# A change to a kernel

A Trainium2 kernel in raw Bass. Each change is traced through the code before it is run; then its result is given, and at the end why.

## The inputs

From the reference program:

~~~python
D_MODEL = 1024
BATCH = 1
SEQ = 256
DEPTH = 1
DEC_BATCH = 8
DEC_SEQ = 1
PAST_LEN = 2048
PAGE_SIZE = 128
N_MIXERS = 2
SSD_EXPAND = 2
SSD_INNER = SSD_EXPAND * D_MODEL
SSD_HEAD_DIM = 64
SSD_HEADS = SSD_INNER // SSD_HEAD_DIM
SSD_GROUPS = 8
SSD_HPG = SSD_HEADS // SSD_GROUPS
SSD_STATE = 128
SSD_CONV = 4
SSD_CHUNK = 128
SSD_GN = SSD_GROUPS * SSD_STATE
SSD_CONV_DIM = SSD_INNER + 2 * SSD_GN
SSD_IN_DIM = SSD_INNER + SSD_CONV_DIM + SSD_HEADS
SC_WIDTH = 3
N_EXPERTS = 32
TOP_K = 4
D_EXPERT = D_MODEL
SWIGLU_LIMIT = 7.0
SWIGLU_ALPHA = 1.702
EPS = 1e-5
kernel_name = 'hybrid_ssd_shortconv_moe_adaln_step'
~~~

The reference program's inputs, by name, type and shape:

~~~text
x_prompt: float32 [1, 256, 1024]
x_sample: float32 [8, 1, 1024]
c_prompt: float32 [1, 1024]
c_sample: float32 [8, 1024]
state_ssm: float32 [8, 32, 64, 128]
state_ssm_conv: float32 [8, 3, 4096]
state_sconv: float32 [8, 2, 1024]
ada_w: float32 [1, 1024, 6144]
ada_b: float32 [1, 6144]
norm1_w: float32 [1, 1024]
norm2_w: float32 [1, 1024]
ssd_w_in: float32 [1024, 6176]
ssd_conv_w: float32 [4, 4096]
ssd_conv_b: float32 [4096]
ssd_dt_bias: float32 [32]
ssd_A_log: float32 [32]
ssd_D: float32 [32]
ssd_norm_w: float32 [2048]
ssd_w_out: float32 [2048, 1024]
sc_w_in: float32 [1024, 3072]
sc_conv_w: float32 [3, 1024]
sc_w_out: float32 [1024, 1024]
router_w: float32 [1, 1024, 32]
router_b: float32 [1, 32]
moe_w_gate_up: float32 [1, 32, 1024, 2048]
moe_b_gate_up: float32 [1, 32, 2048]
moe_w_down: float32 [1, 32, 1024, 1024]
moe_b_down: float32 [1, 32, 1024]
final_norm_w: float32 [1024]
~~~

## The kernel

This version passes the check below. Parts that the changes do not touch are left out, as marked.

~~~python
from contextlib import ExitStack
import concourse.bass as bass
from concourse import mybir
F32 = mybir.dt.float32
I32 = mybir.dt.int32
U32 = mybir.dt.uint32
ALU = mybir.AluOpType
ACT = mybir.ActivationFunctionType
AX = mybir.AxisListType
P = 128
D = 1024
KT = D // P
NP = 256
NS = 8
NT = NP + NS
ROWS = (128, 128, NS)
INNER = 2 * D
HEADS, HD = 32, 64
GROUPS, HPG, STATE = 8, 4, 128
CONV = 4
XC = INNER // P
GC = GROUPS
NCH = XC + 2 * GC
CDIM = NCH * P
CH = 128
NSLOT = 5
NE = 32
TOPK = 4
CAP = 64
MAXPASS = -(-NT // CAP)
LIMIT = 7.0
ALPHA = 1.702
EPS = 1e-5
SEQR = 3 + NP + 4 * NS
SEQC = SEQR - 3
ADA, WIN = "ada", "win"
UNITS = [(ADA, 0), (ADA, 1), (WIN, 4096), (ADA, 2), (WIN, 5120), (ADA, 3), (WIN, 2048), (ADA, 4), (WIN, 3072),
         (ADA, 5), (WIN, 1024), (WIN, 0)]
CHUNKS = []
for _u, (_kind, _col) in enumerate(UNITS):
    if _kind == WIN:
        for _j in ((4, 5, 6, 7, 0, 1, 2, 3) if _col == D else range(8)):
            _c = _col // P + _j
            CHUNKS.append((_u, _j, "z", _c) if _c < XC else (_u, _j, "c", _c - XC))
NCONV = NCH
UNIT_A = [u for u, (k, _) in enumerate(UNITS) if k == ADA]
def build(nc, io):
    with ExitStack() as ctx:
        def sb(name, shape, dt=F32):
            return ctx.enter_context(nc.sbuf_tensor(name, shape, dt))
        def sem(name):
            return ctx.enter_context(nc.semaphore(name))
        mod_d = nc.dram_tensor("mod_d", (9, 4, D), F32, kind="Internal").ap()
        dd_d = nc.dram_tensor("dd_d", (HEADS, 2, NS), F32, kind="Internal").ap()
        acs_d = nc.dram_tensor("acs_d", (HEADS, 2, CH), F32, kind="Internal").ap()
        bc_d = nc.dram_tensor("bc_d", (P, P), F32, kind="Internal").ap()
        BIG = sb("BIG", [P, 24, D])
        XBr = sb("XBr", [P, NCH * NT])
        XT = sb("XT", [P, 3, D])
        SZr = sb("SZr", [P, XC * NT])
        U = sb("U", [P, 10496])
        def cut(base, a, n, **kw):
            v = base[:, a:a + n]
            if kw:
                (k, m), = kw.items()
                v = v.rearrange(f"p ({k} x) -> p {k} x", **{k: m})
            return v
        W = [BIG[:, 8 * i:8 * i + 8, :] for i in range(3)]
        XB = XBr[:, :].rearrange("p (c t) -> p c t", t=NT)
        SZ = SZr[:, :].rearrange("p (c t) -> p c t", t=NT)
        xn = cut(XBr, 0, 3072, t=3)
        CR = XBr[0:9, 3072:4096]
        junk = cut(XBr, 4096, 1024)
        AB = cut(SZr, 0, 1536, u=6)
        MS = cut(SZr, 1536, 1536, u=6)
        dtt = [SZr[0:HEADS, 3072 + i * NT:3072 + (i + 1) * NT] for i in range(4)]
        h1T = cut(U, 0, KT * NT, k=KT)
        RW = cut(U, 2112, 4 * SEQR, k=4)
        HT = cut(U, 3276, NCH * 24, c=NCH)
        CV = cut(U, 4044, 3 * SEQC, k=3)
        HI = U[0:24, 4908:4908 + CDIM]
        BCb = [U[:, 7980:7980 + 2048].rearrange("p (j n) -> p j n", n=P),
               U[:, 2112:2112 + 2048].rearrange("p (j n) -> p j n", n=P)]
        TT = sb("TT", [P, 4, 11, 8])
# ... lines 85 to 91 left out
        bcT = U[:, 10156:10284]
        acsT = dtt[2][:, 0:2 * CH].rearrange("p (c l) -> p c l", c=2)
        cw = sb("cw", [P, P])
        pv = sb("pv", [P, 56])
        m1 = sb("m1", [P, 2, KT, 9])
        scT = sb("scT", [P, KT, 32])
        WDT = sb("WDT", [P, KT, 32])
        DDc = WDT[:, :, :].rearrange("p k h -> p (k h)").rearrange("p (c q s) -> p c q s", c=XC, q=2)
        dd = sb("dd", [HEADS, 2, NS])
        dtok = sb("dtok", [P, 4, 32])
        acst = sb("acst", [P, 2, 32])
        dcy = sb("dcy", [P, 2, 32])
        dec1 = sb("dec1", [P, 32])
        Dbc = sb("Dbc", [P, 32])
# ... lines 106 to 111 left out
        BF = BIG[:, :, :].rearrange("p a b -> p (a b)")
        bcA = [BF[:, o:o + 4096].rearrange("p (h l) -> p h l", h=HEADS) for o in (0, 8192)]
        prevT = BF[:, 4096:6144]
        LT = [bcA[0][:, HPG * i:HPG * i + HPG, :] for i in range(GROUPS)]
# ... lines 116 to 119 left out
        SR = [v.rearrange("p (c n) -> p c n", n=P) for v in
              (U[:, 4908:5932], U[:, 5932:6956], U[:, 6956:7980], BF[:, 4096:5120], BF[:, 5120:6144])]
        TLs = U[0:88, 4160:4672].rearrange("p (u f) -> p u f", u=4)
        CTs = [U[:, 9248 + 512 * i:9760 + 512 * i].rearrange("p (r l) -> p r l", r=4) for i in range(2)]
        CBm = [BF[:, 6144 + 128 * i:6272 + 128 * i] for i in range(2)]
        sq = [U[:, 8192 + 528 * i:8720 + 528 * i].rearrange("p (r l) -> p r l", r=2) for i in range(2)]
        gnr = BF[0:GROUPS, 14336:14336 + NT]
        gsel = BF[0:GROUPS, 14848:15872].rearrange("p (g l) -> p g l", g=GROUPS)
        onecol = sb("onecol", [P, 2 * GROUPS - 1])
        MB = U[:, 0:8192].rearrange("p (q u f) -> p q u f", q=2, u=4)
# ... lines 130 to 133 left out
        BR = XBr[:, 6144:8192]
        h2T = XBr[:, 3072:5184].rearrange("p (k t) -> p k t", k=KT)
        BD = U[:, 4096:5120]
# ... lines 137 to 141 left out
        G = [U[:, 2048 + 192 * i:2240 + 192 * i].rearrange("p (t j) -> p t j", t=3) for i in range(2)]
        o = 8192
        def small(n):
            nonlocal o
            o += n
            return U[:, o - n:o]
        Gw = small(384).rearrange("p (t d j) -> p t d j", t=3, d=2)
        SwT = small(3 * P)
# ... lines 150 to 166 left out
        PSB = [ctx.enter_context(nc.psum_tensor(f"PS{i}", [P, 512], F32)) for i in range(6)]
        PGU = ctx.enter_context(nc.psum_tensor("PGU", [P, 2, 512], F32))
        PS = [PGU[:, 0, :], PGU[:, 1, :]] + [b[:, :] for b in PSB]
# ... lines 170 to 173 left out
        s_scaled item_done samp_ok
        xtok_ps xtok_ok st_act diag_ok cb_ps lt_ok exp_ok mt_ok ce_ok cts_ok y_ps y_ok st_ps st_ok dcy_ok xdec_ok lastx
        hf_ps hf_ok s_hf sq_ok gn_ps gn_rt gn_rc gn_bc gn_ok pool_set ss_ok rt3_ok wo_ps h2_ok h2T_ps h2T_ok lg_ps rt_m rt_e rt_p rt_k pos_ps np_ok
        moe_ready ld_half
        gu_used gath_ps sc_ps actT_ps hgT_ps swT_ps dn_used d_bs d_guf d_G d_g d_act d_add d_t d_gw a_actT
        a_sig a_hg a_hgT a_swT a_o y_done s_out s_y ch_dve ch_act ch_pool""".split()
        S = {n: sem(n) for n in names}
# ... lines 181 to 192 left out
        def gu_src(e, j):
            return gu_w[0, e, 256 * j:256 * j + 256, :] if isinstance(e, int) else \
                gu_w[0, bass.ds(e, 1), 256 * j:256 * j + 256, :].rearrange("o r f -> (o r) f")
        def dn_src(e, j):
            return dn_w[0, e, 512 * j:512 * j + 512, :] if isinstance(e, int) else \
                dn_w[0, bass.ds(e, 1), 512 * j:512 * j + 512, :].rearrange("o r f -> (o r) f")
        def used(eng, u):
            if UNITS[u][0] == ADA:
                eng.wait_ge(S["ada_ps"], UNIT_A.index(u) + 1)
            else:
                eng.wait_ge(S["chunk_ps"], max(n for n, c in enumerate(CHUNKS) if c[0] == u) + 1)
        def last_bank(t, nh):
            return PS[((6, 7), (0, 1), (3, 4))[t][nh]]
        block = ctx.enter_context(nc.Block())
        @block.sync
        def _(sp):
            def wait(name, v):
                sp.wait_ge(S[name], v)
            def small_loads():
                sp.dma_start(WDT[:], io["ssd_w_in"][:, INNER + CDIM:].rearrange("(k p) h -> p k h", p=P))\
                   .then_inc(S["ld_wdt"], 16)
                with nc.allow_non_contiguous_dma(reason="one value per head"):
                    sp.dma_start(hsc[:, 0:1], io["ssd_dt_bias"].rearrange("(h o) -> h o", o=1)).then_inc(S["ld_hs"], 16)
                    sp.dma_start(hsc[:, 1:2], io["ssd_A_log"].rearrange("(h o) -> h o", o=1)).then_inc(S["ld_hs"], 16)
                sp.dma_start(Dbc[:], io["ssd_D"].rearrange("(o h) -> o h", o=1).to_broadcast([P, HEADS]))\
                   .then_inc(S["ld_D"], 16)
            sp.dma_start(XBr[0:1, 3072:4096], io["c_prompt"]).then_inc(S["ld_c"], 16)
# ... lines 220 to 222 left out
            def load_bcb(s):
                if s == 0:
                    wait("s_bcd", 16)
                if s == 1:
                    wait("silu_done", NCONV)
                if s >= 2:
                    wait("item_done", 2 * (s - 1))
                src = bass.AP(tensor=bc_d.tensor, offset=s * 2048, ap=[[0, P], [1, 2048]])
                sp.dma_start(BCb[s % 2].rearrange("p j n -> p (j n)"), src).then_inc(ld_bcb[s % 2], 16)
            def load_state(j):
                s, half = divmod(j, 2)
                if j >= NSLOT:
                    sp.wait_ge(st_s[j % NSLOT], 16 * (j // NSLOT))
                sp.dma_start(SR[j % NSLOT], state_rows[s, D * half:D * half + D, :].rearrange("(c p) n -> p c n", p=P))\
                  .then_inc(ld_s[j % NSLOT], 16)
            for u, (kind, col) in enumerate(UNITS):
# ... lines 239 to 252 left out
                if kind == ADA:
                    src = io["ada_w"][0, :, col * D:(col + 1) * D]
                else:
                    src = io["ssd_w_in"][:, col:col + D]
                first = 0
# ... lines 258 to 293 left out
            sp.dma_start(MB[0:NS, 1, 0:3, :], mod_d[1:9, 0:3, :]).then_inc(S["s_mb"], 16)
            sp.dma_start(n2b, io["norm2_w"][0:1, :].to_broadcast([P, D])).then_inc(S["ld_n2"], 16)
            def load_gu(e, j):
                sp.dma_start(BIG[:, 4 * j:4 * j + 4, :].rearrange("p (k h) f -> p k (h f)", k=2),
                             gu_src(e, j).rearrange("(k p) f -> p k f", p=P)).then_inc(gu_ld[j], 16)
            def load_dn(e, j):
                sp.dma_start(BIG[:, 16 + 4 * j:20 + 4 * j, :],
                             dn_src(e, j).rearrange("(k p) f -> p k f", p=P)).then_inc(dn_ld[j], 16)
# ... lines 302 to 314 left out
            def load_expert(e, it):
                for j in range(4):
                    sp.wait_ge(S["gu_used"], it * 4 + (j - 3))
                    load_gu(e, j)
                for j in range(2):
                    sp.wait_ge(S["dn_used"], it * 2 + (j - 1))
                    load_dn(e, j)
# ... lines 322 to 326 left out
            for t in range(3):
                wait("y_done", t + 1)
                out = io["y_prompt"][0, P * t:P * t + P, :] if t < 2 else io["y_sample"][:, 0, :]
                sp.dma_start(out, XT[0:ROWS[t], t, :]).then_inc(S["s_y"], 16)
            wait("s_y", 48)
        @block.gpsimd
        def _(pool):
            g = nc.gpsimd
            def wait(name, v):
                pool.wait_ge(S[name], v)
# ... lines 337 to 360 left out
                src = bass.AP(tensor=dd_d.tensor, offset=half * 16, ap=[[0, 64], [32, 16], [1, 16]])
                g.dma_start(WDT[64 * half:64 * half + 64, :, :].rearrange("p k (a b) -> p (k a) b", a=2), src)\
                 .then_inc(S["s_ddl"], 16)
            wait("acs_ok", 1)
            g.dma_start(acs_d, acsT).then_inc(S["s_acs"], 16)
            wait("bcT_ok", 1)
            g.dma_start(bc_d, bcT).then_inc(S["s_bcd"], 16)
            wait("s_acs", 16)
            def store_state(j):
                s, half = divmod(j, 2)
                wait("item_done", j + 1)
                g.dma_start(state_out[s, D * half:D * half + D, :].rearrange("(c p) n -> p c n", p=P),
                            SR[j % NSLOT]).then_inc(st_s[j % NSLOT], 16)
            def last_sum(c):
                pool.wait_ge(ld_bc[c], 16)
                g.tensor_tensor(dcy[:, c, :], bcA[c][:, :, CH - 1], acst[:, c, :], ALU.subtract)\
                 .then_inc(S["lastx"], 1)
            def differences(q):
                c, gr = divmod(q, GROUPS)
                if q == 0:
                    wait("lastx", 1)
                if c == 1:
                    wait("y_ps", gr + 1)
                for r in range(HPG):
                    h = gr * HPG + r
                    i = g.tensor_scalar(LT[gr][:, r, :], bcA[c][:, h, :], acst[:, c, h:h + 1], 0.0,
                                        ALU.subtract, ALU.min)
                i.then_inc(S["lt_ok"], 1)
            def decayed(c):
                wait("dcy_ok", c + 1)
                for b in range(4):
                    wait("xtok_ok", 6 * c + b + 1)
                    g.tensor_tensor(xdec[c][:, 512 * b:512 * b + 512].rearrange("p (h d) -> p h d", d=HD),
                                    xdt[c][:, 512 * b:512 * b + 512].rearrange("p (h d) -> p h d", d=HD),
                                    dcy[:, c, 8 * b:8 * b + 8].unsqueeze(2).to_broadcast([P, 8, HD]), ALU.mult)\
                     .then_inc(S["xdec_ok"], 1)
            def diagonals(i):
                pool.wait_ge(st_s[1 + i], 16 * len(range(1 + i, 16, NSLOT)))
                g.tensor_tensor(diagD[i], ident[:].unsqueeze(1).to_broadcast([P, 8, P]),
                                Dcol[:, 8 * i:8 * i + 8].unsqueeze(2).to_broadcast([P, 8, P]), ALU.mult)\
                 .then_inc(S["diag_ok"], 1)
            wait("ms_ok", 6)
            for q in range(4):
                g.dma_start(mod_d[:, :, 256 * q:256 * q + 256], MS[32 * q:32 * q + 9, 2:6, :])\
                 .then_inc(S["s_mod"], 16)
            def load_acs(c):
                used(pool, 9 + c)
                src = bass.AP(tensor=acs_d.tensor, offset=c * CH, ap=[[0, P], [2 * CH, HEADS], [1, CH]])
                g.dma_start(bcA[c], src).then_inc(ld_bc[c], 16)
            load_acs(0)
            for j in range(16):
                store_state(j)
                if j == 3:
                    last_sum(0)
                if 3 <= j < 3 + GROUPS:
                    differences(j - 3)
                if j == 14:
                    load_acs(1)
                    diagonals(0)
            decayed(0)
            diagonals(1)
            last_sum(1)
            for q in range(GROUPS, 16):
                differences(q)
                if q == GROUPS + 1:
                    decayed(1)
            for r in range(NSLOT):
                pool.wait_ge(st_s[r], 16 * len(range(r, 16, NSLOT)))
            wait("y_ok", 16)
            g.memset(h2[:, 2, :], 0.0)
            g.memset(BR, 0.0).then_inc(S["ch_pool"], 1)
            wait("ch_pool", 3)
            g.dma_start(BR[0:NE, :], io["moe_b_gate_up"][0]).then_inc(S["ld_br"], 16)
            wait("gn_ps", GROUPS)
            g.dma_start(RWt[:, :, :], io["router_w"][0].rearrange("(k p) e -> p k e", p=P)).then_inc(S["ld_rt"], 16)
            g.dma_start(rb, io["router_b"][0:1, :].to_broadcast([P, NE])).then_inc(S["ld_rt"], 16)
            g.memset(posx, -1.0)
            g.memset(comb, 0.0)
            g.memset(SwT, 0.0)
            g.memset(Gw, 0.0)
            g.memset(mask, 0.0).then_inc(S["pool_set"], 1)
            wait("wo_ps", 5)
            g.tensor_copy(eye[:, 0:NE], ident[:, 0:NE])
# ... lines 444 to 446 left out
            g.memset(BD, 0.0).then_inc(S["ch_pool"], 1)
            g.dma_start(MB[:, 0, 1, :], io["final_norm_w"].rearrange("(o f) -> o f", o=1).to_broadcast([P, D]))\
             .then_inc(S["ld_fn"], 16)
            wait("ch_pool", 4)
# ... lines 451 to 458 left out
        def _(act):
            a = nc.scalar
            def wait(name, v):
                act.wait_ge(S[name], v)
            def link(ins, k=[0]):
                k[0] += 1
                ins.then_inc(S["ch_act"], 1)
                act.wait_ge(S["ch_act"], k[0])
# ... lines 467 to 473 left out
            def root(at, n, width=3):
                wait("ss_ok", n)
                a.activation(st[:, at:at + width], st[:, at:at + width], ACT.Sqrt, bias=st[:, 15:16], scale=1.0 / D)\
                 .then_inc(S["rt3_ok"], 1)
            root(0, 1)
# ... lines 479 to 486 left out
            for k in range(4):
                a.activation(h1T[:, k, 0:NP], PS[k // 2][:, 256 * (k % 2):256 * (k % 2) + 256], ACT.Identity,
                             bias=m1[:, 0, k, 0:1], scale=m1[:, 1, k, 0:1]).then_inc(S["h1_act"], 1)
            wait("ld_hs", 32)
            a.activation(hsc[:, 2:3], hsc[:, 1:2], ACT.Exp)
            wait("dt_t", 1)
            a.activation(dtt[1], dtt[1], ACT.Exp).then_inc(S["dt_e"], 1)
            wait("dt_u", 1)
            a.activation(dtt[3], dtt[2], ACT.Ln).then_inc(S["dt_l"], 1)
            wait("dt_ok", 1)
            a.activation(dd[:, 1, :], dtt[1][:, NP:NT], ACT.Exp).then_inc(S["dec_ok"], 1)
            def conv_silu(n):
                c = CHUNKS[n][3]
                wait("conv_done", n + 1)
                a.activation(XB[:, c, 0:NP], CV[:, n % 3, 0:NP], ACT.Silu, bias=pv[:, c:c + 1])
                a.activation(XB[:, c, NP:NT], CV[:, n % 3, 259:SEQC:4], ACT.Silu, bias=pv[:, c:c + 1])\
                 .then_inc(S["silu_done"], 1)
            def scale_states(j):
                s, half = divmod(j, 2)
                act.wait_ge(ld_s[j % NSLOT], 16 * (j // NSLOT + 1))
                if j == 0:
                    wait("s_ddl", 32)
                for c in range(8):
                    i = a.mul(SR[j % NSLOT][:, c, :], SR[j % NSLOT][:, c, :], DDc[:, 8 * half + c, 1, s:s + 1])
                i.then_inc(S["s_scaled"], 1)
            def token_rows(m):
                c, b = divmod(m, 6)
                wait("xtok_ps", m + 1)
                if b >= 4:
                    if m == 10:
                        act.wait_ge(st_s[0], 16 * len(range(0, 16, NSLOT)))
                    i = a.copy(Btok[c][:, 512 * (b - 4):512 * (b - 4) + 512], PS[m % 2])
                else:
                    for h in range(8 * b, 8 * b + 8):
                        i = a.mul(xdt[c][:, HD * h:HD * h + HD], PS[m % 2][:, HD * (h % 8):HD * (h % 8) + HD],
                                  dtok[:, c, h:h + 1])
                i.then_inc(S["xtok_ok"], 1)
            for n, (u, j, kind, c) in enumerate(CHUNKS):
                wait("chunk_ps", n + 1)
                ps = PS[n % 4][:, 0:NT]
                if kind == "z":
                    if n == NCONV:
                        wait("s_acs", 16)
                        wait("dtTok_ps", 1)
                    if n == NCONV + 4:
                        wait("s_mod", 64)
                    a.activation(SZ[:, c, :], ps, ACT.Silu).then_inc(S["chunk_evac"], 1)
                    if n > NCONV:
                        scale_states(n - NCONV - 1)
                    if n == NCONV + 15:
                        token_rows(0)
                        token_rows(1)
                else:
                    if n == 0:
                        wait("consts_dve", 1)
                        wait("s_out", 48)
                    if n >= 4:
                        wait("conv_done", n - 3)
                    a.copy(RW[:, n % 4, 3:3 + NP], ps[:, 0:NP])
                    a.copy(RW[:, n % 4, 262:SEQR:4], ps[:, NP:NT]).then_inc(S["chunk_evac"], 1)
                    if n >= 1:
                        conv_silu(n - 1)
                    if n == NCONV - 1:
                        conv_silu(n)
            scale_states(15)
            for m in range(2, 6):
                token_rows(m)
            def exp_differences(q):
                wait("lt_ok", q + 1)
                a.activation(LT[q % GROUPS], LT[q % GROUPS], ACT.Exp).then_inc(S["exp_ok"], 1)
            def exp_sums(gr):
                if gr >= 2:
                    wait("y_ps", GROUPS + gr - 1)
                a.activation(CTs[gr % 2], bcA[1][:, HPG * gr:HPG * gr + HPG, :], ACT.Exp).then_inc(S["ce_ok"], 1)
            def state_copy(gr):
                wait("st_ps", gr + 1)
                if gr == 0:
                    for r in (3, 4):
                        act.wait_ge(st_s[r], 16 * len(range(r, 16, NSLOT)))
                a.copy(prevT[:, 256 * gr:256 * gr + 256], PS[6 + gr % 2][:, 0:256]).then_inc(S["st_act"], 1)
            def square(gr):
                if gr == 0:
                    wait("samp_ok", 1)
                wait("y_ok", GROUPS + gr + 1)
                if gr >= 2:
                    wait("gn_ps", gr - 1)
                a.activation(sq[gr % 2], SZ[:, 2 * gr:2 * gr + 2, :], ACT.Square).then_inc(S["sq_ok"], 1)
            for c in range(2):
                wait("lastx", c + 1)
                a.activation(dcy[:, c, :], dcy[:, c, :], ACT.Exp).then_inc(S["dcy_ok"], 1)
                if c == 1:
                    link(a.activation(dec1[:], bcA[1][:, :, CH - 1], ACT.Exp))
                for gr in range(GROUPS):
                    if c == 1:
                        exp_sums(gr)
                    exp_differences(c * GROUPS + gr)
                    if c == 1 and gr >= 2:
                        square(gr - 2)
                if c == 0:
                    for gr in range(GROUPS):
                        state_copy(gr)
                        if gr < 6:
                            token_rows(6 + gr)
            for gr in (GROUPS - 2, GROUPS - 1):
                square(gr)
            wait("gn_ps", GROUPS)
            a.activation(gnr, PS[0][0:GROUPS, 0:NT], ACT.Sqrt, bias=st[0:GROUPS, 15:16], scale=1.0 / 256)\
             .then_inc(S["gn_rt"], 1)
            for b in range(4):
                wait("hf_ps", b + 1)
                a.copy(xdt[0][:, 512 * b:512 * b + 512], PS[2 + b % 2]).then_inc(S["hf_ok"], 1)
            act.wait_ge(S["hf_ok"], 4)
            act.dma_start(io["new_ssm_prompt"][0].rearrange("h p n -> (h p) n").rearrange("(c q) n -> q c n", q=P),
                          xdt[0].rearrange("p (c n) -> p c n", n=P)).then_inc(S["s_hf"], 16)
            def h2_columns(i, t):
                wait("h2T_ps", i + 1)
                R = ROWS[t]
                if t == 2:
                    ins = a.copy(h2T[:, :, NP:NT], PS[5][:, 0:64].rearrange("p (k r) -> p k r", k=KT))
                else:
                    for b in range(2):
                        ins = a.copy(h2T[:, 4 * b:4 * b + 4, 128 * t:128 * t + R],
                                     PS[(6, 0)[t] + b].rearrange("p (k r) -> p k r", k=4))
                ins.then_inc(S["h2T_ok"], 1)
            def exp_logits(i, t):
                R = ROWS[t]
                wait("rt_m", i + 1)
                a.activation(ex[0:R, 0:4], m8[0:R, 0:4], ACT.Exp, bias=m8[0:R, 7:8]).then_inc(S["rt_e"], 1)
            root(6, 2, 1)
            h2_columns(0, 2)
# ... lines 617 to 620 left out
            root(5, 4, 1)
            a.activation(st[:, 14:15], st[:, 15:16], ACT.Exp)
            h2_columns(2, 1)
            exp_logits(1, 0)
# ... lines 625 to 628 left out
            def expert_out(x):
                for nh in range(2):
                    i = a.copy(osb[64 * x:64 * x + 64, 512 * nh:512 * nh + 512], PS[5][64 * nh:64 * nh + 64, :])
                i.then_inc(S["a_o"], 1)
# ... lines 633 to 636 left out
            with act.Fori(0, npass * (NE // 2)) as it:
                for x in range(2):
                    f = it * 2 + x
                    act.wait_ge(S["d_g"], f + 1)
                    a.activation(sg, gg, ACT.Sigmoid, scale=ALPHA).then_inc(S["a_sig"], 1)
                    act.wait_ge(S["gath_ps"], f + 2)
                    a.copy(hg, PS[2]).then_inc(S["a_hg"], 1)
# ... lines 644 to 659 left out
        def _(pe):
            t_ = nc.tensor
            def wait(name, v):
                pe.wait_ge(S[name], v)
            def mm(out, lhsT, rhs, start=True, stop=True):
                return t_.matmul(out, lhsT, rhs, start=start, stop=stop)
            wait("consts_pool", 1)
            wait("silu_c", 1)
# ... lines 668 to 680 left out
            def loaded(u):
                pe.wait_ge(ld_w[u % 3], 16 * (u // 3 + 1))
            def ada(u):
                a = UNIT_A.index(u)
                if u == 1:
                    wait("ld_half", 16)
                else:
                    loaded(u)
                if a >= 2:
# ... lines 690 to 718 left out
            for k in range(KT):
                wait("h1_act", min(k + 1, 4))
                wait("h1_dve", max(k - 2, 1))
                i = mm(PS[7][0:32, 0:NT], WDT[:, k, :], h1T[:, k, :], k == 0, k == KT - 1)
            i.then_inc(S["dt_ps"], 1)
            n = 0
            for u, (kind, col) in enumerate(UNITS):
                if u < 2:
                    continue
                if u == 11:
                    wait("bcT_ok", 1)
                    wait("conv_done", NCONV)
                    for q in range(4):
                        i = t_.transpose(PS[4][0:88, P * q:P * q + P],
                                         TT[:, q, :, :].rearrange("p t c -> p (t c)"), ident[:])
                    i.then_inc(S["tl_ps"], 1)
                if kind == ADA:
                    ada(u)
                else:
                    loaded(u)
                    for _ in range(8):
# ... lines 740 to 747 left out
                if u == 2:
                    wait("dt_ok", 1)
                    for q in range(4):
                        i = t_.transpose(PS[4][:, 32 * q:32 * q + 32], dtt[q // 2][:, CH * (q % 2):CH * (q % 2) + CH],
                                         ident[0:32, 0:32])
                    i.then_inc(S["dtTok_ps"], 1)
# ... lines 754 to 763 left out
            def cb(q):
                c, gr = divmod(q, GROUPS)
                if q >= 2:
                    wait("mt_ok", q - 1)
                i = mm(PS[2 + q % 2][:, 0:CH], XB[:, XC + gr, CH * c:CH * c + CH],
                       XB[:, XC + GC + gr, CH * c:CH * c + CH])
                i.then_inc(S["cb_ps"], 1)
            def square_sums(gr):
                wait("sq_ok", gr + 1)
                for m in range(2):
                    i = mm(PS[0][0:GROUPS, 0:NT], onecol[:, GROUPS - 1 - gr:2 * GROUPS - 1 - gr], sq[gr % 2][:, m, :],
                           gr == 0 and m == 0, gr == GROUPS - 1 and m == 1)
                i.then_inc(S["gn_ps"], 1)
            def turn_tokens(m):
                c, b = divmod(m, 6)
                if m == 0:
                    wait("chunk_evac", 48)
                if m >= 2:
                    wait("xtok_ok", m - 1)
                first = XC if b >= 4 else 0
                for r in range(4):
                    i = t_.transpose(PS[m % 2][:, P * r:P * r + P],
                                     XB[:, first + 4 * (b % 4) + r, CH * c:CH * c + CH], ident[:])
                i.then_inc(S["xtok_ps"], 1)
            for m in range(6):
                turn_tokens(m)
            cb(0)
            for c in range(2):
                for gr in range(GROUPS):
                    q = c * GROUPS + gr
                    if q + 1 < 16:
                        cb(q + 1)
                    if c == 1:
                        wait("st_act", gr + 1)
                    if q in (0, 4):
                        wait("diag_ok", q // 4 + 1)
                    if q == 0:
                        wait("tl_ok", 1)
                    if q >= 2:
                        wait("y_ok", q - 1)
                    for pair in range(2):
                        cc = 2 * gr + pair
                        mm(PS[4 + q % 2][:, CH * pair:CH * pair + CH], diagD[cc // 8][:, cc % 8, :],
                           XB[:, cc, CH * c:CH * c + CH], pair == 0, False)
                    wait("mt_ok", q + 1)
                    if c == 1:
                        wait("cts_ok", gr + 1)
                    if gr == 0:
                        wait("xtok_ok", 6 * c + 6)
                    for pair in range(2):
                        for r in (2 * pair, 2 * pair + 1):
                            h = HPG * gr + r
                            out = PS[4 + q % 2][64 * (r % 2):64 * (r % 2) + 64, CH * pair:CH * pair + CH]
                            i = mm(out, xdt[c][:, HD * h:HD * h + HD], LT[gr][:, r, :], False, c == 0 and pair == 1)
                            if c == 1:
                                i = mm(out, prevT[:, HD * h:HD * h + HD], CTs[gr % 2][:, r, :], False, pair == 1)
                    i.then_inc(S["y_ps"], 1)
                    if gr % 2 == 0:
                        wait("xdec_ok", 4 * c + gr // 2 + 1)
                    if q == 0:
                        wait("samp_ok", 1)
                    if q >= 10:
                        wait("st_ok", q - 9)
                    elif q >= 2:
                        wait("st_act", q - 1)
                    mm(PS[6 + q % 2][:, 0:256], Btok[c][:, P * gr:P * gr + P], xdec[c][:, 256 * gr:256 * gr + 256])\
                        .then_inc(S["st_ps"], 1)
                    if q < 6:
                        turn_tokens(6 + q)
                    if c == 1 and gr >= 2:
                        square_sums(gr - 2)
            for gr in (GROUPS - 2, GROUPS - 1):
                square_sums(gr)
            wait("st_ok", GROUPS)
            for b in range(4):
                if b >= 2:
                    wait("hf_ok", b - 1)
                for m in range(4):
                    i = t_.transpose(PS[2 + b % 2][:, P * m:P * m + P],
                                     prevT[:, 512 * b + P * m:512 * b + P * m + P], ident[:])
                i.then_inc(S["hf_ps"], 1)
            def group_scale(gr):
                if gr >= 3:
                    wait("gn_ok", gr - 2)
                mm(PS[5 + gr % 3][:, 0:NT], gsel[:, gr, :], gnr).then_inc(S["gn_bc"], 1)
            wait("gn_rc", 1)
            for gr in range(3):
                group_scale(gr)
            wait("hf_ok", 4)
            def project(k, t):
                w = W[2] if k < 8 else W[0]
                for nh in range(2):
                    ins = mm(PS[2 * t + nh], SZ[:, k, CH * t:CH * t + CH], w[:, k % 8, 512 * nh:512 * nh + 512],
                             k == 0, k == XC - 1)
                if k == XC - 1:
                    ins.then_inc(S["wo_ps"], 1)
            def project_samples(half):
                w = W[2] if half == 0 else W[0]
                for k8 in range(8):
                    k = 8 * half + k8
                    for q in range(4):
                        i = t_.matmul(PS[4][32 * q:32 * q + NS, 0:256], SZ[:, k, NP:NT], w[:, k8, 256 * q:256 * q + 256],
                                      start=(k == 0), stop=(k == XC - 1), tile_position=(0, 32 * q))
                i.then_inc(S["wo_ps"], 1)
            def h2_turn(i, t):
                R = ROWS[t]
                wait("h2_ok", i + 1)
                for k in range(KT):
                    if i == 2 and k == KT // 2:
                        wait("h2_ok", 4)
                    out = PS[5][:, 8 * k:8 * k + 8] if t == 2 else PS[(6, 0)[t] + k // 4][:, P * (k % 4):P * (k % 4) + R]
                    ins = t_.transpose(out, h2[0:R, t, P * k:P * k + P], ident[0:R, 0:R])
                ins.then_inc(S["h2T_ps"], 1)
            def logits(i, t):
                R = ROWS[t]
                wait("h2T_ok", i + 1)
                if i == 2:
                    wait("rt_m", 1)
                for k in range(KT):
                    ins = mm(PS[(5, 4, 4)[t]][0:R, 32 * t:32 * t + 32], h2T[:, k, CH * t:CH * t + R], RWt[:, k, :],
                             k == 0, k == KT - 1)
                ins.then_inc(S["lg_ps"], 1)
# ... lines 886 to 900 left out
            for nh in range(2):
                for k in range(8, XC):
                    i = mm(PS[2 + nh], SZ[:, k, CH:2 * CH], W[0][:, k - 8, 512 * nh:512 * nh + 512], False, k == XC - 1)
                    if nh == 1 and k == 11:
                        wait("ld_rt", 32)
# ... lines 906 to 912 left out
            for t in range(3):
                R = ROWS[t]
# ... lines 915 to 917 left out
            for t in range(3):
                R = ROWS[t]
# ... lines 920 to 924 left out
            def gather(x):
                for t in range(3):
                    for hf in range(2):
                        i = mm(PS[2][64 * hf:64 * hf + 64, :], G[x][:, t, :], h2[:, t, 512 * hf:512 * hf + 512],
                               t == 0, t == 2)
                i.then_inc(S["gath_ps"], 1)
            def turn_rows():
                for c in range(4):
                    i = t_.transpose(PS[3][:, P * c:P * c + P], hg[:, P * c:P * c + P], ident[:])
                i.then_inc(S["hgT_ps"], 1)
            def scatter(it, t):
                pe.wait_ge(S["d_add"], it * 3 + (t + 1))
                for nh in range(2):
                    i = mm(PS[6 + nh], SwT[:, P * t:P * t + P], osb[:, 512 * nh:512 * nh + 512])
                i.then_inc(S["sc_ps"], 1)
# ... lines 940 to 946 left out
            with pe.Fori(0, npass * (NE // 2)) as it:
                for x in range(2):
# ... lines 949 to 968 left out
                    if x == 0:
                        pe.wait_ge(S["a_o"], it * 2 + 1)
                        scatter(it, 0)
                    else:
                        scatter(it, 2)
                    pe.wait_ge(S["d_act"], f + 1)
# ... lines 975 to 1008 left out
        def _(dve):
            v = nc.vector
            def wait(name, val):
                dve.wait_ge(S[name], val)
            k_ = [0]
            def link(ins):
                k_[0] += 1
                ins.then_inc(S["ch_dve"], 1)
                dve.wait_ge(S["ch_dve"], k_[0])
# ... lines 1018 to 1021 left out
            def rstd(x, at, jk, n):
                for t in range(3):
                    R = ROWS[t]
                    i = v.tensor_tensor_reduce(jk[0:R, :], x[0:R, t, :], x[0:R, t, :], 1.0, 0.0, ALU.mult, ALU.add,
                                               st[0:R, at + t:at + t + 1])
                    if t < 2:
                        link(i)
                i.then_inc(S["ss_ok"], 1)
                wait("rt3_ok", n)
                link(v.reciprocal(st[:, at:at + 3], st[:, at:at + 3]))
# ... lines 1032 to 1034 left out
            for t in range(3):
                R = ROWS[t]
# ... lines 1037 to 1039 left out
            def mod_rows(a):
                if a == 0:
                    wait("ld_ab", 64)
                wait("ada_ps", a + 1)
                v.tensor_tensor(MS[:, a, :], PS[5 + 2 * (a % 2)][:, 0:256], AB[:, a, :], ALU.add)\
                 .then_inc(S["ms_ok"], 1)
# ... lines 1046 to 1054 left out
            link(v.tensor_scalar(m1[:, 1, :, :], m1[:, 1, :, :], 1.0, None, ALU.add))
            v.tensor_tensor(m1[:, 1, :, :], m1[:, 1, :, :], pv[:, 32:40].unsqueeze(2).to_broadcast([P, KT, 9]),
                            ALU.mult).then_inc(S["m1_ok"], 1)
            dve.wait_ge(S["m1_ok"], 1)
# ... lines 1059 to 1067 left out
            link(v.tensor_scalar(dtt[0], PS[7][0:32, 0:NT], hsc[:, 0:1], None, ALU.add))
            v.scalar_tensor_tensor(dtt[1], dtt[0], -1.0, dtt[0], ALU.mult, ALU.min).then_inc(S["dt_t"], 1)
            wait("dt_e", 1)
            v.tensor_scalar(dtt[2], dtt[1], 1.0, None, ALU.add).then_inc(S["dt_u"], 1)
# ... lines 1072 to 1090 left out
            wait("hist_ok", 1)
            for n in range(NCONV):
                u, j, _, c = CHUNKS[n]
                if n in (8, 16, 24):
# ... lines 1095 to 1114 left out
                if n == 17:
                    wait("acs_ps", 1)
                    v.tensor_copy(acst[:].rearrange("p a b -> p (a b)"), PS[6][:, 0:64])
                    v.tensor_copy(acsT, PS[6][0:32, 128:384].rearrange("p (c l) -> p c l", c=2))\
                     .then_inc(S["acs_ok"], 1)
# ... lines 1120 to 1126 left out
            mod_rows(5)
            wait("silu_done", NCONV)
            wait("s_ddl", 32)
            link(v.tensor_tensor(xdtS[:], XB[:, 0:XC, NP:NT], DDc[:, :, 0, :], ALU.mult))
            wait("m1_ok", 1)
            junkp = [PS[6], PS[7]]
            for j in range(16):
# ... lines 1134 to 1149 left out
                if j == 10:
                    wait("tl_ps", 1)
                    v.tensor_copy(TLs.rearrange("p u f -> p (u f)"), PS[4][0:88, :]).then_inc(S["tl_ok"], 1)
            link(v.tensor_tensor(xdtS[:], XB[:, 0:XC, NP:NT], Dcol[:].unsqueeze(2).to_broadcast([P, XC, NS]), ALU.mult))
            link(v.tensor_tensor(yS[:], yS[:], xdtS[:], ALU.add))
            wait("chunk_evac", 48)
            v.tensor_tensor(SZ[:, :, NP:NT], yS[:], SZ[:, :, NP:NT], ALU.mult).then_inc(S["samp_ok"], 1)
            def y_rows(q):
                c, gr = divmod(q, GROUPS)
                wait("y_ps", q + 1)
                z = SZ[:, 2 * gr:2 * gr + 2, CH * c:CH * c + CH]
                v.tensor_tensor(z, PS[4 + q % 2][:, 0:256].rearrange("p (m l) -> p m l", m=2), z, ALU.mult)\
                 .then_inc(S["y_ok"], 1)
            def state_after(q):
                gr = q - GROUPS
                wait("st_ps", q + 1)
                pr = prevT[:, 256 * gr:256 * gr + 256]
                p3 = pr.rearrange("p (h d) -> p h d", d=HD)
                link(v.tensor_tensor(p3, p3, dec1[:, HPG * gr:HPG * gr + HPG].unsqueeze(2)
                                     .to_broadcast([P, HPG, HD]), ALU.mult))
                v.tensor_tensor(pr, pr, PS[6 + q % 2][:, 0:256], ALU.add).then_inc(S["st_ok"], 1)
            for c in range(2):
                for gr in range(GROUPS):
                    q = c * GROUPS + gr
                    wait("cb_ps", q + 1)
                    link(v.tensor_tensor(CBm[q % 2], PS[2 + q % 2][:, 0:CH], utri[:], ALU.mult))
                    wait("exp_ok", q + 1)
                    v.tensor_tensor(LT[gr], LT[gr], CBm[q % 2].unsqueeze(1).to_broadcast([P, HPG, CH]),
                                    ALU.mult).then_inc(S["mt_ok"], 1)
                    if c == 1:
                        wait("ce_ok", gr + 1)
                        v.tensor_tensor(CTs[gr % 2], CTs[gr % 2],
                                        XB[:, XC + GC + gr, CH:2 * CH].unsqueeze(1).to_broadcast([P, HPG, CH]),
                                        ALU.mult).then_inc(S["cts_ok"], 1)
                    if q >= 1:
                        y_rows(q - 1)
                    if q > GROUPS:
                        state_after(q - 1)
            y_rows(15)
            state_after(15)
            v.tensor_copy(gsel, ident[0:GROUPS, 0:GROUPS].unsqueeze(2).to_broadcast([GROUPS, GROUPS, P]))
            wait("gn_rt", 1)
            v.reciprocal(gnr, gnr).then_inc(S["gn_rc"], 1)
            dve.wait_ge(S["y_ok"], 16)
            for gr in range(GROUPS):
                wait("gn_bc", gr + 1)
                for m in range(2):
                    i = v.scalar_tensor_tensor(SZ[:, 2 * gr + m, :], SZ[:, 2 * gr + m, :],
                                               pv[:, 40 + 2 * gr + m:41 + 2 * gr + m], PS[5 + gr % 3][:, 0:NT],
                                               ALU.mult, ALU.mult)
                i.then_inc(S["gn_ok"], 1)
            wait("s_mb", 32)
# ... lines 1202 to 1204 left out
            def mix(i, t):
                R = ROWS[t]
                q = t // 2
                wait("wo_ps", i + 2)
                if t == 2:
# ... lines 1210 to 1213 left out
                    link(v.tensor_tensor(XT[0:NS, 2, :], XT[0:NS, 2, :], scr[0:NS, :], ALU.add))
                else:
                    for nh in range(2):
                        ins = v.tensor_tensor(PS[2 * t + nh], PS[2 * t + nh], MB[:, 0, 0, 512 * nh:512 * nh + 512],
# ... lines 1218 to 1230 left out
            def route(i, t):
                R = ROWS[t]
# ... lines 1233 to 1277 left out
            for t in range(3):
                R = ROWS[t]
                i = v.tensor_tensor(mask[0:R, t, :], mask[0:R, t, :], PS[6][0:R, 32 * t:32 * t + 32], ALU.mult)
            link(i)
            def places(p_):
                for t in range(3):
                    R = ROWS[t]
                    ins = v.tensor_scalar(posx[0:R, NE * p_:NE * p_ + NE, t], mask[0:R, t, :], -1.0 - CAP * p_, None,
                                          ALU.add)
                link(ins)
            places(0)
            def gather_matrix(x, i):
                return v.tensor_tensor(G[x], iota[:].unsqueeze(1).to_broadcast([P, 3, CAP]),
                                       posx[:, bass.ds(i, 1), :].rearrange("p o t -> p (o t)").unsqueeze(2)
                                       .to_broadcast([P, 3, CAP]), ALU.is_equal)
            def bias_select(x, e):
                return v.tensor_copy(bsel[x], eye[:, bass.ds(e, 1)].to_broadcast([P, 64]))
            gather_matrix(0, 0).then_inc(S["d_G"], 1)
            for p_ in range(1, MAXPASS):
# ... lines 1297 to 1311 left out
            def adds(it, t):
                dve.wait_ge(S["sc_ps"], it * 3 + (t + 1))
                R = ROWS[t]
                for nh in range(2):
                    y = acc[0:R, t, 512 * nh:512 * nh + 512]
                    i = v.tensor_tensor(y, y, PS[6 + nh][0:R, :], ALU.add)
                i.then_inc(S["d_add"], 1)
            with dve.Fori(0, npass) as ps:
                with dve.Fori(0, NE // 2) as pair:
                    it = ps * (NE // 2) + pair
                    for x in range(2):
                        f = it * 2 + x
                        gather_matrix(1 - x, f + 1).then_inc(S["d_G"], 1)
                        dve.wait_ge(S["gu_used"], f * 4 + 4)
                        v.tensor_scalar(gg, flat[:, 0::2], LIMIT, None, ALU.min).then_inc(S["d_g"], 1)
                        v.tensor_scalar(uu, flat[:, 1::2], -LIMIT, LIMIT, ALU.max, ALU.min)\
                         .then_inc(S["d_guf"], 1)
                        dve.wait_ge(S["d_guf"], f + 2)
# ... lines 1330 to 1335 left out
                        v.tensor_tensor(Gw[:, :, x, :], G[x], comb[:, bass.ds(pair * 2 + x, 1), :]
                                        .rearrange("p o t -> p (o t)").unsqueeze(2).to_broadcast([P, 3, CAP]),
                                        ALU.mult).then_inc(S["d_gw"], 1)
                        dve.wait_ge(S["d_gw"], f + 1)
                        if x == 0:
                            adds(it, 1)
            def y_rows_out(t):
                R = ROWS[t]
                wait("rt3_ok", 5 + t)
                link(v.reciprocal(st[0:R, 8 + t:9 + t], st[0:R, 8 + t:9 + t]))
                v.scalar_tensor_tensor(XT[0:R, t, :], acc[0:R, t, :], st[0:R, 8 + t:9 + t], MB[0:R, 0, 1, :],
                                       ALU.mult, ALU.mult).then_inc(S["y_done"], 1)
            wait("ld_fn", 48)
            dve.wait_ge(S["d_add"], npass * (3 * NE // 2) + 1)
            for t in range(3):
                R = ROWS[t]
                link(v.tensor_tensor(acc[0:R, t, :], acc[0:R, t, :], MB[0:R, t // 2, 3, :], ALU.mult))
                link(v.tensor_tensor(acc[0:R, t, :], acc[0:R, t, :], XT[0:R, t, :], ALU.add))
            for t in range(3):
                R = ROWS[t]
# ... lines 1356 to 1366 left out
_UNUSED = ("sc_w_in", "sc_conv_w", "sc_w_out")
_OUTS = [("y_prompt", (1, NP, D)), ("y_sample", (NS, 1, D)), ("new_ssm_prompt", (1, HEADS, HD, STATE)),
# ... lines 1369 to 1371 left out
def kernel(**inputs):
# ... lines 1373 to 1378 left out
    for name, x in inputs.items():
# ... lines 1380 to 1383 left out
        io[name] = nc.dram_tensor(f"in_{name}", x.shape, _mybir.dt.from_np(x.dtype), kind="ExternalInput").ap()
    for name, shape in _OUTS:
        io[name] = nc.dram_tensor(f"out_{name}", shape, _mybir.dt.float32, kind="ExternalOutput").ap()
    build(nc, io)
    r = _run(nc, [arrays], core_ids=[0])
    return tuple(r.results[0][f"out_{name}"] for name, _ in _OUTS)
~~~

## The check

Each version is built for the chip and then run in the instruction-level simulator with its race detector on. The run must end, and the outputs must be finite and agree with the reference within bounds. A version can fail by a data race, a semaphore race, a deadlock, NaN or inf, wrong values, a read of memory that it has not written, or a refusal by the build. The simulator fills memory that was never written with NaN and refuses most reads of bytes that still belong to an earlier tile. The race detector takes semaphore waits and drains, with what follows from them, as order. Queue order serves between TensorE's matmuls and transposes, except in the row-tile case below; on another engine it does not order a compute instruction's write after an earlier compute instruction's read, whatever the distance. It also counts as data races, when nothing orders them, two engines on one PSUM bank and 32-partition quadrant, reads included; two matmuls from different row tiles of one tiling mode into one bank and quadrant; and two Pool instructions in which different Q7 cores both read or both write the same 16 partitions, the cores being counted from each operand's start partition. A wait on an engine's compute instruction covers its earlier compute instructions. Most reads of SBUF or PSUM bytes last written under another tensor's name are refused, padding included.

## Change 1, to the kernel above

~~~diff
--- before.py
+++ after.py
@@ -381,11 +381,9 @@
                     wait("lastx", 1)
                 if c == 1:
                     wait("y_ps", gr + 1)
-                for r in range(HPG):
-                    h = gr * HPG + r
-                    i = g.tensor_scalar(LT[gr][:, r, :], bcA[c][:, h, :], acst[:, c, h:h + 1], 0.0,
-                                        ALU.subtract, ALU.min)
-                i.then_inc(S["lt_ok"], 1)
+                heads = slice(HPG * gr, HPG * gr + HPG)
+                g.tensor_tensor(LT[gr], bcA[c][:, heads, :], acst[:, c, heads].unsqueeze(2).to_broadcast([P, HPG, CH]),
+                                ALU.subtract).then_inc(S["lt_ok"], 1)
             def decayed(c):
                 wait("dcy_ok", c + 1)
                 for b in range(4):
@@ -409,15 +407,17 @@
                 g.dma_start(bcA[c], src).then_inc(ld_bc[c], 16)
             load_acs(0)
             for j in range(16):
+                if j == 15:
+                    decayed(0)
                 store_state(j)
                 if j == 3:
                     last_sum(0)
                 if 3 <= j < 3 + GROUPS:
                     differences(j - 3)
+                if j == 12:
+                    diagonals(0)
                 if j == 14:
                     load_acs(1)
-                    diagonals(0)
-            decayed(0)
             diagonals(1)
             last_sum(1)
             for q in range(GROUPS, 16):
@@ -521,6 +521,12 @@
                         i = a.mul(xdt[c][:, HD * h:HD * h + HD], PS[m % 2][:, HD * (h % 8):HD * (h % 8) + HD],
                                   dtok[:, c, h:h + 1])
                 i.then_inc(S["xtok_ok"], 1)
+            def exp_differences(q):
+                wait("lt_ok", q + 1)
+                a.activation(LT[q % GROUPS], LT[q % GROUPS], ACT.Exp).then_inc(S["exp_ok"], 1)
+            def exp_decay(c):
+                wait("lastx", c + 1)
+                a.activation(dcy[:, c, :], dcy[:, c, :], ACT.Exp).then_inc(S["dcy_ok"], 1)
             for n, (u, j, kind, c) in enumerate(CHUNKS):
                 wait("chunk_ps", n + 1)
                 ps = PS[n % 4][:, 0:NT]
@@ -531,6 +537,10 @@
                     if n == NCONV + 4:
                         wait("s_mod", 64)
                     a.activation(SZ[:, c, :], ps, ACT.Silu).then_inc(S["chunk_evac"], 1)
+                    if n == NCONV + 15:
+                        exp_decay(0)
+                        exp_differences(0)
+                        exp_differences(1)
                     if n > NCONV:
                         scale_states(n - NCONV - 1)
                     if n == NCONV + 15:
@@ -551,9 +561,6 @@
             scale_states(15)
             for m in range(2, 6):
                 token_rows(m)
-            def exp_differences(q):
-                wait("lt_ok", q + 1)
-                a.activation(LT[q % GROUPS], LT[q % GROUPS], ACT.Exp).then_inc(S["exp_ok"], 1)
             def exp_sums(gr):
                 if gr >= 2:
                     wait("y_ps", GROUPS + gr - 1)
@@ -572,21 +579,23 @@
                     wait("gn_ps", gr - 1)
                 a.activation(sq[gr % 2], SZ[:, 2 * gr:2 * gr + 2, :], ACT.Square).then_inc(S["sq_ok"], 1)
             for c in range(2):
-                wait("lastx", c + 1)
-                a.activation(dcy[:, c, :], dcy[:, c, :], ACT.Exp).then_inc(S["dcy_ok"], 1)
                 if c == 1:
+                    exp_decay(1)
                     link(a.activation(dec1[:], bcA[1][:, :, CH - 1], ACT.Exp))
                 for gr in range(GROUPS):
                     if c == 1:
                         exp_sums(gr)
-                    exp_differences(c * GROUPS + gr)
+                    if c == 1 or gr >= 2:
+                        exp_differences(c * GROUPS + gr)
                     if c == 1 and gr >= 2:
                         square(gr - 2)
                 if c == 0:
+                    token_rows(6)
+                    token_rows(7)
                     for gr in range(GROUPS):
                         state_copy(gr)
-                        if gr < 6:
-                            token_rows(6 + gr)
+                        if gr < 4:
+                            token_rows(8 + gr)
             for gr in (GROUPS - 2, GROUPS - 1):
                 square(gr)
             wait("gn_ps", GROUPS)
@@ -787,6 +796,8 @@
                 i.then_inc(S["xtok_ps"], 1)
             for m in range(6):
                 turn_tokens(m)
+            for m in (6, 7):
+                turn_tokens(m)
             cb(0)
             for c in range(2):
                 for gr in range(GROUPS):
@@ -828,8 +839,8 @@
                         wait("st_act", q - 1)
                     mm(PS[6 + q % 2][:, 0:256], Btok[c][:, P * gr:P * gr + P], xdec[c][:, 256 * gr:256 * gr + 256])\
                         .then_inc(S["st_ps"], 1)
-                    if q < 6:
-                        turn_tokens(6 + q)
+                    if q < 4:
+                        turn_tokens(8 + q)
                     if c == 1 and gr >= 2:
                         square_sums(gr - 2)
             for gr in (GROUPS - 2, GROUPS - 1):
@@ -1174,8 +1185,8 @@
                     wait("cb_ps", q + 1)
                     link(v.tensor_tensor(CBm[q % 2], PS[2 + q % 2][:, 0:CH], utri[:], ALU.mult))
                     wait("exp_ok", q + 1)
-                    v.tensor_tensor(LT[gr], LT[gr], CBm[q % 2].unsqueeze(1).to_broadcast([P, HPG, CH]),
-                                    ALU.mult).then_inc(S["mt_ok"], 1)
+                    v.scalar_tensor_tensor(LT[gr], LT[gr], 1.0, CBm[q % 2].unsqueeze(1).to_broadcast([P, HPG, CH]),
+                                           ALU.min, ALU.mult).then_inc(S["mt_ok"], 1)
                     if c == 1:
                         wait("ce_ok", gr + 1)
                         v.tensor_tensor(CTs[gr % 2], CTs[gr % 2],
~~~

### Trace

1. Hunks in order.
- Pool `differences`: four `tensor_scalar` (subtract, min 0) become one `tensor_tensor` subtract over `LT[gr]`, [128, 4, 128]; one `lt_ok` increment as before.
- Pool loop: `decayed(0)` moves ahead of `store_state(15)`; `diagonals(0)` moves from j 14 to j 12.
- ACT: `exp_differences` is defined earlier and `exp_decay` is new. Chunk `NCONV + 15` runs `exp_decay(0)` and differences 0 and 1 before `scale_states(14)`.
- ACT later: `exp_decay(1)` only for c 1; differences 0 and 1 skipped for c 0; `token_rows(6)` and `(7)` precede `state_copy(0)`; 8 to 11 follow copies 0 to 3.
- PE: `turn_tokens(6)` and `(7)` precede `cb(0)`; 8 to 11 follow q 0 to 3.
- DVE: LT product becomes `scalar_tensor_tensor` with min 1.0, then mult.

2. Is the Pool subtraction the same arithmetic and legal? For gr 0, heads 0 to 3, `bcA[c][:, 0:4, :]` is [128, 4, 128], and `acst[:, c, 0:4].unsqueeze(2).to_broadcast(...)` gives the same shape. All three operands are SBUF fp32 starting at partition 0, so no core meets another core's partitions. For c 0, output and input are the same elements in place. For c 1, input is BF 8192 onward and output BF 0:4096, guarded by `wait("y_ps", gr + 1)`. The old heads and indices match for gr 7 too: 28 to 31.

3. Does removing min 0 change kept values? Partition s, column l holds acs[l] minus acs[s]. Softplus steps times a negative A make acs fall, so kept cells (l at or above s) have differences at or below zero. There exp is at most 1 and min 1.0 changes nothing. Masked cells are positive and may exceed 88, where exp overflows to inf. `ALU.min` with 1.0 comes before the multiply by `CBm`, which is zero there under `utri`, so the product is 1 times 0, not inf times 0. No NaN follows and outputs stay finite. An inf may nevertheless sit in `LT` between the ACT and DVE instructions; the size of dt and A is not given. This stays a risk only if intermediate infinities are refused.

4. Is the DVE form legal? One `scalar_tensor_tensor` with in0 `LT[gr]`, an immediate, and in1 the broadcast `CBm`: both SBUF tensors start at partition 0, no different-quadrant pair. The link after `CBm` and `exp_ok` still precede it.

5. Can ACT at chunk `NCONV + 15` hang on `lastx` 1 and `lt_ok` 2? The chunk evacuation increment is issued first, making 48. `scale_states(13)` ran at `NCONV + 14`; it needed load 13, which waits `st_s[3]` at 32, that is stores 3 and 8. So Pool has passed j 3 to 7: `last_sum(0)` and differences 0 to 4 have been issued ahead of store 8. Neither wait depends on states 14 or 15. `load_acs(0)` needs only `ada_ps` 6. No cycle.

6. Counts on `exp_ok` and `dcy_ok`. Order of exp differences is 0, 1, then 2 to 7, then 8 to 15: sixteen increments, in q order. DVE waits q + 1 unchanged. `dcy_ok` gets 1 early and 2 at c 1. `exp_decay(1)` waits `lastx` 2, so `dcy[:, 1]` is written before it is read.

7. Does `decayed(0)` before `store_state(15)` close a loop? It needs `dcy_ok` 1 and `xtok_ok` 1 to 4. ACT reaches `token_rows(2)` after `scale_states(15)`, whose load 15 needs `st_s[0]` at 48: stores 0, 5, 10. Item 15 and store 15 are not in the chain. `load_acs(1)` at j 14 is before it and needs only unit 10. `token_rows(10)` waits `st_s[0]` at 64; store 15 follows `decayed(0)`, which needs no row beyond 3. It ends.

8. `diagonals(0)` at j 12 waits `st_s[1]` at 16 times len(1, 6, 11), 48. Store 11 has been issued at j 11, so the wait can be met, and there is no load 16 for slot 1. `diagD` and the writer of `Dcol` are left out. `Dcol` would have to be ready before item 12 completes; the printed lines do not contradict it. `diag_ok` order stays 0 then 1.

9. PE and ACT token sequence. PE `turn_tokens(6)` waits `xtok_ok` 5, `(7)` waits 6; ACT does rows 2 to 5 without needing `cb`. Banks: PS[0] and PS[1], guarded by m - 1, so evacuation of m - 2 precedes each rewrite. ACT rows 6 and 7 wait `xtok_ps` 7 and 8, both issued before `cb(0)`. After q 0, `turn_tokens(8)` waits `xtok_ok` 7; ACT row 8 follows `state_copy(0)`, which waits `st_ps` 1. After q 3, `turn_tokens(11)` waits 10, row 9, after `state_copy(1)`. PE at q 3 waits `st_act` 2, met by the same copies. Total is twelve increments. At q 8, `xtok_ok` 12 is met. PS[0] and PS[1] are disjoint from cb banks 2 and 3, y banks 4 and 5.

10. Do the earlier writes hit live bytes? Previously `xdec[0]` was written after item 16 was done, and `xdt[1]` after `st_ps` 1, hence after `samp_ok`. Now `xdec[0]` follows only `item_done` 15, and `xdt[1]` rows 6 and 7 follow no item completion. Item 15 uses `BCb[1]`, U 2112:4160, and slot 0. If either new target lay there, a race would follow. The definitions of `xdt` and `xdec` are left out (lines 116 to 119). Vacant 2048-column regions include U 0:2048, BF 12288:14336 and BF 14336:16384, enough for `xdt[0]`, `xdt[1]` and `xdec[0]`. No printed line shows a clash, and none excludes it.

11. Does anything lose a wait on `dcy` or `LT`? `decayed(0)` still waits `dcy_ok` 1 after ACT's in-place exp. ACT's in-place exp of LT waits `lt_ok`, and DVE waits `exp_ok`. For c 1 the Pool rewrite of LT waits for PE's `y_ps`, itself after `mt_ok`. These chains hold.

12. Weighing: semaphore chains and arithmetic close. The riskiest new access is the early write of `xdt[1]` and `xdec[0]`, whose placement is unprinted; next is an overflow to inf inside masked `LT` cells, closed for values by `ALU.min, ALU.mult`. Neither reaches a failure on the printed lines, so a pass is the forecast, with limited confidence.

Verdict before the run: it passes the check (chance of passing: 56 in 100).

### Result

The version produced NaN or inf.

~~~text
NonfiniteError: dt.float32@BIG_set:[[24576, 128], [1, 512]]_acted has 856 nonfinite elements, 1.30615234375%
~~~

## Trying a fix

Step 3 names it: after `ALU.subtract` without min 0, ACT's `ACT.Exp` writes inf into masked `LT` cells. The message counts 856 of one group's 128 × 512 results, 1.306%. DVE's min comes too late; the clamp can return to Pool's `tensor_scalar`, without another in-place pass.

~~~diff
--- before.py
+++ after.py
@@ -382,7 +382,9 @@
                 if c == 1:
                     wait("y_ps", gr + 1)
-                heads = slice(HPG * gr, HPG * gr + HPG)
-                g.tensor_tensor(LT[gr], bcA[c][:, heads, :], acst[:, c, heads].unsqueeze(2).to_broadcast([P, HPG, CH]),
-                                ALU.subtract).then_inc(S["lt_ok"], 1)
+                for r in range(HPG):
+                    h = gr * HPG + r
+                    i = g.tensor_scalar(LT[gr][:, r, :], bcA[c][:, h, :], acst[:, c, h:h + 1], 0.0,
+                                        ALU.subtract, ALU.min)
+                i.then_inc(S["lt_ok"], 1)
             def decayed(c):
                 wait("dcy_ok", c + 1)
~~~

Every input of the exp in `LT` is again at or below zero, so no group of either chunk can overflow; `lt_ok` still rises once per group, on the last of four instructions. DVE's min 1.0 stays and is harmless. The reordering is kept. The main risk is a race that the first fault hid: the earlier writes of `xdt[1]` and `xdec[0]`, whose placement is left out, may meet bytes still read by item 15. Chance of passing: 75 in 100.

The patched version passed the check.

The run confirms that the restored clamp before `ACT.Exp` removes the nonfinite values and that the kept reordering raises no race; the patched version was not run on a chip. The patch cures the fault and adds no wait. It gives up the change's single Pool subtraction per group, with four `tensor_scalar` instructions back. The `1.0` with `ALU.min` left on DVE is now redundant.

## Why change 1 failed

The check lists NaN or inf among its failures, and the message shows that it applies this to an activation's own result, not only to the outputs. An exponential therefore needs a bounded exponent in every cell that it computes, the masked ones included. Before the change, `0.0, ALU.subtract, ALU.min` on Pool kept each exponent at or below zero.

On a chip (not run), by the code's arithmetic min(inf, 1) is 1 and the masked factor is 0, so the final values should be right. Only the checker objects; the ScalarE page gives +Inf→+Inf for exp and describes no fault.

The trace in hindsight. Step 3 reached the mechanism, then set it aside: "This stays a risk only if intermediate infinities are refused." They are: the check lists "NaN or inf" as a failure of its own, beside wrong values. Step 12's "closed for values by `ALU.min, ALU.mult`" holds for the final product, but its "Neither reaches a failure on the printed lines" does not follow from it, since that min runs after ACT has written inf.

The magnitude was dismissed as not given. The printed clamp ahead of `ACT.Exp` was the warning. The largest masked difference in a chunk of 128 spans 127 softplus steps, each scaled by `exp` of `A_log`; steps near 0.7 with a scale of 1 already come to about 88.9, beside the 88.7 limit above which the fp32 exponential is inf, so overflow could not be set aside.

Step 10's worry, early writes of `xdt[1]` and `xdec[0]`, concerns moves that the patched version keeps, and it passes with the race detector on; no fault showed there. That step's claim that rows 6 and 7 "follow no item completion" is false: they come after `scale_states(15)`, whose load waits for store 10, and store 10 waits for `item_done` 11. The semaphore counts of steps 5 to 9, such as 48 for `st_s[0]` at load 15 and 64 at row 10, recount correctly.

To carry over. When a clamp moves from before an exponential to after it, bound the exponent in the masked cells as well, and judge the exponential's own output by the check's rule on infinities along the way, not only the final product.
